# A change to a kernel

A Trainium2 kernel in raw Bass. Each change is traced through the code before it is run; then its result is given, and at the end why.

## The inputs

From the reference program:

~~~python
D_MODEL = 1024
BATCH = 1
SEQ = 512
DEPTH = 2
HEAD_DIM = 64
N_HEADS_A = 8
N_HEADS_B = 8
WIDTH_A = N_HEADS_A * HEAD_DIM
WIDTH_B = N_HEADS_B * HEAD_DIM
DILATED_CONFIGS = ((128, 1), (512, 4), (2048, 16))
SEG = 128
Q_BLOCK = 128
RET_HEADS = 4
RET_QK_DIM = D_MODEL // RET_HEADS
RET_V_DIM = 2 * D_MODEL // RET_HEADS
RET_CHUNK = 128
MLP_HIDDEN = 4 * D_MODEL
RMS_EPS = 1e-6
GN_EPS = 1e-6
EVEN_IN = 3 * WIDTH_A + 3 * WIDTH_B + N_HEADS_B
ODD_IN = 6 * D_MODEL
N_EVEN = (DEPTH + 1) // 2
N_ODD = DEPTH // 2
kernel_name = "hybrid_dilated_fox_retention_trunk"
_drawn_inputs = setup_inputs
def setup_inputs(seed: int = 0) -> dict:
    key = jax.random.key(seed)
    ks = jax.random.split(key, 12)
    f32 = jnp.float32
    out_scale = (2.0 * DEPTH) ** -0.5
    def dense(k, shape, fan_in, scale=1.0):
        return jax.random.normal(k, shape, f32) * (scale * fan_in ** -0.5)
    return {
        "x": jax.random.normal(ks[0], (BATCH, SEQ, D_MODEL), f32),
        "norm_mix_g": 1.0 + 0.02 * jax.random.normal(ks[1], (DEPTH, D_MODEL), f32),
        "norm_ffn_g": 1.0 + 0.02 * jax.random.normal(ks[2], (DEPTH, D_MODEL), f32),
        "even_w_in": dense(ks[3], (N_EVEN, D_MODEL, EVEN_IN), D_MODEL),
        "even_b_f": 2.0 + 0.5 * jax.random.normal(ks[4], (N_EVEN, N_HEADS_B), f32),
        "even_w_out": dense(ks[5], (N_EVEN, WIDTH_A + WIDTH_B, D_MODEL), WIDTH_A + WIDTH_B, out_scale),
        "odd_w_in": dense(ks[6], (N_ODD, D_MODEL, ODD_IN), D_MODEL),
        "odd_w_out": dense(ks[7], (N_ODD, 2 * D_MODEL, D_MODEL), 2 * D_MODEL, out_scale),
        "ffn_w_in": dense(ks[8], (DEPTH, D_MODEL, MLP_HIDDEN), D_MODEL),
        "ffn_w_out": dense(ks[9], (DEPTH, MLP_HIDDEN, D_MODEL), MLP_HIDDEN, out_scale),
        "final_g": 1.0 + 0.02 * jax.random.normal(ks[10], (D_MODEL,), f32),
    }
def setup_inputs(seed=0):
    import zlib
    import numpy as np
    out = dict(_drawn_inputs(seed))
    spreads = {}
    factors = {'norm_mix_g': 3.677, 'norm_ffn_g': 3.289, 'final_g': 2.927}
    for name, (base, spread) in spreads.items():
        noise = np.random.default_rng([zlib.crc32(name.encode()), seed]).standard_normal(out[name].shape)
        drawn = base * np.exp(spread * noise) if base else spread * noise
        out[name] = jnp.asarray(drawn.astype(out[name].dtype))
    for name, factor in factors.items():
        out[name] = (out[name] * factor).astype(out[name].dtype)
    return out
~~~

## The kernel

This version passes the check below. Parts that the changes do not touch are left out, as marked.

~~~python
from contextlib import ExitStack
import numpy as np
import concourse.bass as bass
from concourse import mybir
F32 = mybir.dt.float32
F32R = mybir.dt.float32r
BF16 = mybir.dt.bfloat16
ALU = mybir.AluOpType
ACT = mybir.ActivationFunctionType
P = 128
S = 512
D = 1024
TT = S // P
KT = D // P
HD = 64
# ... lines 16 to 20 left out
CHUNKS = HID // D
EPS = 1e-6
PASSES = ((0, 0), (0, 1), (1, 0))
# ... lines 24 to 31 left out
SECOND = ((A11, B11), (S1, T1), (A12, B21), (S4, B22), (S2, T2), (S3, T3), (A22, T4))
VALUES = (tuple(b for _, b in FIRST), tuple(b for _, b in SECOND))
PRODUCTS = ((0, True, (-1, 6), (-1, 2), (1, 0), False),
# ... lines 35 to 40 left out
W_SLOTS = 3
# ... lines 42 to 55 left out
USE = {key: n for n, key in enumerate(USES)}
PRODUCT_COUNT = {key: n for n, key in enumerate(k for k in USES if k[0] != "qk")}
SUM_COUNT = {section: 16 * n + 16 for n, section in enumerate(x for x in SECTIONS if x[0] != "qk")}
TILES = {}
# ... lines 60 to 77 left out
        _loads[load_tile(_key)] += 2 if _section[0] == "qk" else 1
# ... lines 79 to 84 left out
def token_tile(norm, i):
    return MLP_END_ORDER[i] if norm in (2, 4) else i
def ht_count(norm, i, b):
    if norm in (0, 2):
# ... lines 89 to 96 left out
def use_slot(use):
    return (use + 2) % W_SLOTS
def a_slot(g, i):
    return (7 * g + i) % A_SLOTS
def use_done(use, t=1):
    return 2 * PRODUCT_COUNT[USES[use]] + t + 1
def products_done(g, i, t=1):
    return use_done(second_use(g, i), t)
def added(g, i, t=1):
    return 14 * g + 2 * i + t + 1
# ... lines 107 to 113 left out
FIRST_X, FIRST_Z, FIRST_Y = 2, 0, 4
# ... lines 115 to 162 left out
def trunk(nc, x_in, norm_mix_g, norm_ffn_g, even_w_in, even_b_f, even_w_out, odd_w_in, odd_w_out,
# ... lines 164 to 167 left out
    out_tiles = out.rearrange("b (t p) d -> (b t) p d", p=P)
# ... lines 169 to 172 left out
    with ExitStack() as ctx:
        def sb(name, shape, dt=F32):
            return ctx.enter_context(nc.sbuf_tensor(name, shape, dt))
        def sem(name):
            return ctx.enter_context(nc.semaphore(name))
        w_slots = [sb(f"w{s}", [P, 2, 4, 512], F32R) for s in range(W_SLOTS)]
# ... lines 179 to 186 left out
        gain = sb("gain", [P, D])
# ... lines 188 to 194 left out
        h_f = nc.alloc_sbuf_tensor_at("h_f", [P, 16384], F32, offset=h_at)
# ... lines 196 to 202 left out
        ssum = sb("ssum", [P, 4])
        var = sb("var", [P, 4])
        rstd = sb("rstd", [P, 4])
# ... lines 206 to 215 left out
        k_lo = x_q[:, 2 * D:4 * D].rearrange("p (s h n) -> p s h n", s=2, h=2)
        ROWS = (slice(0, HD), slice(HD, P))
# ... lines 218 to 223 left out
        gate = arena[0:NFOX, 4096:6144].rearrange("p (s n) -> p s n", s=4)
        negc = o_sb[0:NFOX, :]
        causal = table[:, 0, 0:P]
        zeros = arena[:, 10496:10752].bitcast(BF16)
        xn = arena[:, 4096:6144].rearrange("p (s n) -> p s n", s=2)
        junk = arena[:, 6656:7680]
# ... lines 230 to 235 stand in the diff
        hf = arena[:, 4096:8192].rearrange("p (k n) -> p k n", k=8)
        a_ring = [arena_q[:, o:o + 2048].rearrange("p (a k n) -> p a k n", a=2, k=4) for o in (8192, 0, 2048)]
        s_tmp = gain[:, :].rearrange("p (k n) -> p k n", k=4)
        LOW, HIGH = slice(0, 256), slice(256, 512)
        H_BLOCK = {A11: 0, A12: 1, A22: 3, S1: 4, S4: 5, S2: 6, S3: 7}
        H_BLOCK_A21 = 2
        def a_blocks(stage):
            first, second = hf[:, 0:4], hf[:, 4:8]
            if stage == "out":
                return {"11": y_even[:, :, LOW], "12": y_odd[:, :, LOW], "21": y_even[:, :, HIGH], "22": y_odd[:, :, HIGH]}
# ... lines 246 to 248 left out
            if stage == 0:
                return {"11": first[:, :, LOW], "12": second[:, :, LOW], "21": first[:, :, HIGH], "22": second[:, :, HIGH]}
            return {"11": second[:, :, HIGH], "12": first[:, :, HIGH], "21": second[:, :, LOW], "22": first[:, :, LOW]}
# ... lines 252 to 255 left out
        def xn_of(norm):
            return (xn, xn_start, xn_end, xn_end, xn_end)[norm]
        def panel_part(s, a, k):
            return w_slots[PAIRS[s][k // 4]][:, a, k % 4, :]
        def panel_quarter(s, a, c):
            return w_slots[PAIRS[s][c // 2]][:, a, 2 * (c % 2):2 * (c % 2) + 2, :]
        def w_flat(slot, a, half):
            return w_slots[slot][:, a].rearrange("p k n -> p (k n)")[:, 1024 * half:1024 * half + 1024]
        def residual_part(i, t):
            rows, cols = PRODUCTS[i][4]
            return x[:, 2 * rows + t, 512 * cols:512 * cols + 512]
        def out_part_of(i, t):
            rows, cols = PRODUCTS[i][4]
# ... lines 269 to 286 left out
        y_sb = arena[:, 0:2048].rearrange("p (t n) -> p t n", t=TT)
        decay = (arena[:, 2048:2560], gain[:, 0:512])
# ... lines 289 to 293 left out
        rv_parts = [arena_q[:, o:o + 2048].rearrange("p (t n) -> p t n", t=TT) for o in (4096, 6144)]
        rv_f = arena[:, 6144:8192].rearrange("p (t n) -> p t n", t=TT)
        ATT_OFF = (0, 512, 896, 1152)
        QK_BANK = (2, 3, 0, 1)
        oT = [arena_r[:, 0:8, :], arena_r[:, 8:16, :]]
        bank = [ctx.enter_context(nc.psum_tensor(f"bank{i}", [P, 512], F32)) for i in range(8)]
# ... lines 300 to 306 left out
        x_landed = [sem(f"x_landed{t}") for t in range(TT)]
        ident_landed = sem("ident_landed")
        const_landed = sem("const_landed")
        wf_landed = sem("wf_landed")
        gain_landed = sem("gain_landed")
        first_gain = sem("first_gain")
        decay_landed = [sem(f"decay_landed{n}") for n in range(2)]
# ... lines 314 to 319 stand in the diff
        wf_hi = sem("wf_hi")
        wf_lo = sem("wf_lo")
        ss_ready = sem("ss_ready")
        var_ready = sem("var_ready")
        rstd_ready = sem("rstd_ready")
        xn_ready = sem("xn_ready")
        xnT_done = sem("xnT_done")
# ... lines 327 to 360 left out
        last_relu = sem("last_relu")
# ... lines 362 to 365 left out
        p_done = sem("p_done")
        p_added = sem("p_added")
# ... lines 368 to 396 left out
        out_saved = [sem(f"out_saved{i}") for i in range(2)]
        block = ctx.enter_context(nc.Block())
        @block.sync
        def _(sp):
            def load_x(t):
                sp.dma_start(x[:, t, :], x_tiles[t]).then_inc(x_landed[t], 16)
            def quarter(n, c, srcs):
                if n == 0:
                    pass
                else:
                    sp.wait_ge(lo_split, 4 * n + c - 3)
                for e, src in enumerate(srcs):
# ... lines 409 to 411 left out
                    sp.dma_start(dst, src).then_inc(raw_landed[c], 16)
# ... lines 413 to 428 left out
            sp.dma_start(gain[:, :], gains[0].to_broadcast([P, D])).then_inc(first_gain, 16)
            sp.dma_start(ident[:, :], c_ident).then_inc(ident_landed, 16)
            first = e_panel(0)
# ... lines 432 to 438 left out
            with nc.allow_non_contiguous_dma(reason="eight biases, one a partition"):
                for dst, src in ((causal, c_causal), (delta, c_delta), (lncount, c_lncount),
                                 (bias_f[:, :], even_b_f.rearrange("a f -> f a"))):
                    sp.dma_start(dst, src).then_inc(const_landed, 16)
# ... lines 443 to 446 left out
            sp.wait_ge(pv_done, NHEAD)
            for t in range(TT):
                load_x(t)
            def split_done(key, half):
                sp.wait_ge(m_lo, 2 * USE[key] + half + 1)
            def added_by(section, values, half):
                for value in values:
                    sp.wait_ge(t_made[value][half], SUM_COUNT[section])
            def tile_free(key, half):
                kind, n, part = key
                if (kind, n) == ("mlp", 0):
                    tile = load_tile(key)
                    if tile < 2:
                        sp.wait_ge(lo_split, 4 * (PAN_O - 1) + 2 * tile + half + 1)
                    else:
                        sp.wait_ge(job_done, JOB_O - 4)
# ... lines 463 to 470 left out
                elif part == (0 if kind == "qk" else B21):
# ... lines 472 to 475 left out
            def block_in(key):
# ... lines 477 to 479 left out
                for half in range(2):
                    tile_free(key, half)
                    dst = raws[tile][:, 1024 * half:1024 * half + 1024].rearrange("p (k n) -> p k n", k=2)
                    if kind == "qk":
                        r0 = 512 * k + 256 * half
                        for kk in range(2):
                            src = w_odd[r0 + P * kk:r0 + P * kk + P, 0:2 * D].rearrange("p (w n) -> p w n", w=2)
                            sp.dma_start(dst[:, kk].rearrange("p (w n) -> p w n", w=2),
                                         src[:, :, 256 * n:256 * n + 256]).then_inc(m_landed[2 * tile + half], 16)
                        continue
# ... lines 490 to 492 left out
                        w, r0, c0 = ffn_w_out[n // (2 * CHUNKS)], 1024 * (n // 2 % CHUNKS) + 512 * (1 - k), 512 * c
                    elif kind == "vg":
                        w, r0, c0 = w_odd, 512 * k, 2 * D + 2 * D * c + 512 * n
                    else:
                        w, r0, c0 = w_oout, 1024 * n + 512 * k, 512 * c
                    src = w[r0 + 256 * half:r0 + 256 * half + 256, c0:c0 + 512].rearrange("(k p) n -> p k n", p=P)
                    sp.dma_start(dst, src).then_inc(m_landed[2 * tile + half], 16)
# ... lines 500 to 512 stand in the diff
        def _(pe):
            def turn_xn(norm, t):
                pe.wait_ge(xn_ready, 4 * norm + t + 1)
                for b in range(2):
                    if t >= 2:
                        if norm >= 1:
                            pe.wait_ge(h_copied, 8 * (norm - 1) + 2 * (t - 2) + b + 1)
# ... lines 520 to 522 left out
                    for k in range(4):
                        mm = pe.transpose(dst[:, P * k:P * k + P],
                                          xn_of(norm)[:, t % 2, P * (4 * b + k):P * (4 * b + k) + P], ident[:, :])
                    mm.then_inc(xnT_done, 1)
            def first_stage(g, i):
                layer, use = g // CHUNKS, first_use(g, i)
                norm = 2 * layer + 1
                op, value = FIRST[i]
                first = (FIRST_X, FIRST_Z, FIRST_Y, FIRST_Y, FIRST_X, FIRST_X, FIRST_X)[i]
# ... lines 532 to 536 left out
                for b in range(2):
                    if i == 0:
                        if g == 0 and b == 1:
                            turn_xn(norm, 2)
                        if g % CHUNKS:
                            pe.wait_ge(last_relu, 2 * (g - 1) + b + 1)
# ... lines 543 to 547 left out
                    elif i == 1:
                        if g % CHUNKS:
                            pe.wait_ge(p_added, added(g - 1, 6, b))
# ... lines 551 to 554 left out
                    elif i == 2:
                        if g % CHUNKS:
                            pe.wait_ge(p_added, added(g - 1, 3, b))
# ... lines 558 to 565 left out
                    for m in range(2):
# ... lines 567 to 570 left out
                        for k in range(4):
                            if b == 0 and m == 0 and k % 2 == 0:
                                pe.wait_ge(m_lo, 2 * use + k // 2 + 1)
                            for n, (p, q) in enumerate(PASSES):
                                c = P * (2 * b + m)
                                mm = pe.matmul(bank[first + b][:, 256 * m:256 * m + 256],
                                               w_slots[use_slot(use)][:, p, k, c:c + P], h_ops[:, H_BLOCK[op], q, k, :],
                                               start=(i < 3 and m == 0 and k == 0 and n == 0),
                                               stop=(k == 3 and n == 2), skip_group_check=True)
                    mm.then_inc(p_done, 1)
            def second_stage(g, i, t, turned=None):
                first, starts, (dg, before), _, _, _ = PRODUCTS[i]
                use = second_use(g, i)
                if g % CHUNKS or dg == 0:
                    pe.wait_ge(p_added, added(g + dg, before, t))
# ... lines 586 to 591 left out
                if t == 0:
                    pe.wait_ge(a_lo, 7 * g + i + 1)
                for k in range(4):
                    if t == 0 and k % 2 == 0:
                        pe.wait_ge(m_lo, 2 * use + k // 2 + 1)
                    if turned == 0 and k == 2:
                        pe.wait_ge(p_added, added(g, 3))
# ... lines 599 to 608 stand in the diff
                    first_stage(g, i)
                for i in range(7):
                    for t in range(2):
                        if g == CHUNKS - 1 and i == 6:
                            second_stage(g, i, t, t)
                        else:
                            second_stage(g, i, t)
# ... lines 616 to 804 left out
            def w_ready(use, k):
                if k % 2 == 0:
                    pe.wait_ge(m_lo, 2 * use + k // 2 + 1)
            def qk_part(h, q, part, tokens, waits):
                use = USE["qk", h, part]
                first = QK_BANK[q]
# ... lines 811 to 822 left out
            def first_qk():
                pe.wait_ge(hT_lo, HT_BASE[2] + 4)
                for q in range(4):
                    if q == 0:
                        pe.wait_ge(last_relu, 2 * CHUNKS)
                    if q >= 2:
                        pe.wait_ge(p_added, added(CHUNKS - 1, 6, q - 2))
# ... lines 830 to 867 left out
            def value_gate(h, i, tiles=range(2)):
                op, value = FIRST[i]
                use = USE["vg", h, value]
                first = (2, 4, 0, 0, 2, 2, 2)[i]
                if h == 0 and op in (S1, S4, S2, S3):
                    pe.wait_ge(hs_lo, 4 + (S1, S4, S2, S3).index(op) + 1)
                for b in tiles:
# ... lines 875 to 890 left out
                    for k in range(4):
                        if b == 0:
                            w_ready(use, k)
                        for n, (p, q) in enumerate(PASSES):
                            mm = pe.matmul(bank[first + b][:, :], h_ops[:, H_BLOCK[op], p, k, P * b:P * b + P],
                                           w_slots[use_slot(use)][:, q, k, :],
                                           start=(i < 3 and k == 0 and n == 0), stop=(k == 3 and n == 2),
                                           skip_group_check=True)
                    mm.then_inc(p_done, 1)
# ... lines 900 to 923 left out
            def out_product(p, i, t):
                h = 2 * p + 1
                first, starts, (_, before) = OUT_BANK[i], PRODUCTS[i][1], PRODUCTS[i][2]
                use = USE["out", p, SECOND[i][1]]
# ... lines 928 to 957 left out
                mm.then_inc(p_done, 1)
# ... lines 959 to 984 left out
        def _(act):
            def split(n, c, slot, first_job=None):
# ... lines 987 to 989 left out
                nc.scalar.activation(panel_quarter(slot, 0, c), raw[:, c], ACT.Copy).then_inc(hi_split, 1)
            def square_sum(norm, t):
                if norm == 0:
                    act.wait_ge(x_landed[t], 16)
                elif norm == 1:
                    act.wait_ge(dev, DEV_O - (3 - t))
                elif norm == 3:
                    act.wait_ge(o_added, out_added(1, 3, t) if t < 2 else out_added(1, 6, t - 2))
                elif t < 2:
                    act.wait_ge(p_added, added(CHUNKS * (norm // 2) - 1, 4, t))
                else:
                    act.wait_ge(p_added, added(CHUNKS * (norm // 2) - 1, 6, t - 2))
                if norm >= 1 or t >= 1:
# ... lines 1003 to 1014 stand in the diff
                act.wait_ge(ss_ready, 16 + TT - 2)
# ... lines 1016 to 1021 stand in the diff
                    c = P * token_tile(norm, t)
                    nc.scalar.activation(hT[0][:, 4 * b:4 * b + 4, c:c + P],
                                         bank[4 + 2 * (t % 2) + b][:, :].rearrange("p (k n) -> p k n", k=4),
                                         ACT.Copy).then_inc(hT_hi, 1)
            def turned_hi(norm, t, b):
                tile = token_tile(norm, t)
                c = P * (tile % 2)
                nc.scalar.activation(h_ops[:, 2 * (tile // 2) + b, 0, :, c:c + P],
                                     bank[4 + 2 * (t % 2) + b][:, :].rearrange("p (k n) -> p k n", k=4),
                                     ACT.Copy).then_inc(hT_hi, 1)
            def h_parts(norm, t):
                for b in range(2):
                    act.wait_ge(xnT_done, 8 * norm + 2 * t + b + 1)
                    src = bank[4 + 2 * (t % 2) + b][:, :].rearrange("p (k n) -> p k n", k=4)
                    if norm == 2 or t < 2:
                        turned_hi(norm, t, b)
                    if norm == 3:
                        act.wait_ge(oa_lo, operand_count(1, 6))
                    nc.scalar.activation(f32_block(norm, t, b), src, ACT.Copy).then_inc(h_copied, 1)
            def h_sum_hi(norm, op):
                act.wait_ge(s_made, sums_of(norm) + (S1, S2, S4, S3).index(op) + 1)
                nc.scalar.activation(h_ops[:, H_BLOCK[op], 0], a_source("odd" if norm in (2, 3) else 0, op),
                                     ACT.Copy).then_inc(hs_hi, 1)
            def use_hi(key, half):
                use, tile = USE[key], use_tile(key)
                if use < W_SLOTS:
                    act.wait_ge(job_done, JOB_O - 4 * (use == 0))
                else:
                    act.wait_ge(*used(use - W_SLOTS))
# ... lines 1051 to 1054 left out
                nc.scalar.activation(w_flat(use_slot(use), 0, half), raws[tile][:, 1024 * half:1024 * half + 1024],
                                     ACT.Copy).then_inc(m_hi, 1)
# ... lines 1057 to 1064 left out
            def part_copy(g, n, b):
                act.wait_ge(p_done, use_done(first_use(g, (0, 2, 3)[n]), b))
# ... lines 1067 to 1073 left out
                nc.scalar.activation(hidden_part(j, b, tokens), pair_of(first, b), ACT.Copy).then_inc(part_copied[n], 1)
# ... lines 1075 to 1078 left out
            def relu_last(g, b):
                act.wait_ge(p_done, use_done(first_use(g, 6), b))
                if g % CHUNKS == 0:
                    act.wait_ge(hs_lo, 8 * (g // CHUNKS) + 4)
                nc.scalar.activation(hidden_part(0, b, HIGH), pair_of(FIRST_X, b), ACT.Relu).then_inc(last_relu, 1)
            def square(g, n):
# ... lines 1085 to 1087 left out
                else:
                    act.wait_ge(last_relu, 2 * g + 2)
                nc.scalar.activation(block, block, ACT.Square).then_inc(m_square, 1)
            def operand_hi(g, i):
                op = SECOND[i][0]
                if i >= A_SLOTS:
                    act.wait_ge(p_done, products_done(g, i - A_SLOTS))
                elif g % CHUNKS:
                    act.wait_ge(p_done, products_done(g - 1, i + 7 - A_SLOTS))
# ... lines 1097 to 1100 left out
                nc.scalar.activation(a_ring[a_slot(g, i)][:, 0], a_source(1, op), ACT.Copy).then_inc(a_hi, 1)
            def mlp(g):
# ... lines 1103 to 1155 left out
                elif g < CHUNKS:
                    use_hi_both(("qk", 0, 0))
                    square_sum(2, 0)
                    square_sum(2, 1)
                    use_hi(("qk", 0, 1), 0)
                    h_parts(2, 0)
                    use_hi(("qk", 0, 1), 1)
                    h_parts(2, 1)
                    square_sum(2, 2)
                    square_sum(2, 3)
                    h_parts(2, 2)
                    h_parts(2, 3)
                else:
                    square_sum(4, 0)
# ... lines 1170 to 1176 stand in the diff
                    square_sum(norm, 0)
                    square_sum(norm, 1)
                h_parts(norm, 0)
                if norm == 1:
                    square_sum(norm, 2)
                    h_parts(norm, 1)
                    square_sum(norm, 3)
                    w_hi_both(stage, 1)
                    w_hi(stage, 2, 0)
                else:
                    h_parts(norm, 1)
                    square_sum(norm, 2)
                    w_hi_both(stage, 1)
                    square_sum(norm, 3)
                    w_hi(stage, 2, 0)
                h_parts(norm, 2)
# ... lines 1193 to 1195 left out
                h_parts(norm, 3)
# ... lines 1197 to 1199 left out
            square_sum(0, 0)
# ... lines 1201 to 1203 left out
            square_sum(0, 1)
# ... lines 1205 to 1212 left out
            nc.scalar.activation(wf_stack[:, :, 0:32].rearrange("p k (a n) -> p k a n", a=4),
                                 wf.rearrange("p k (a n) -> p k a n", a=1).to_broadcast([P, KT, 4, NFOX]),
                                 ACT.Copy).then_inc(wf_hi, 1)
            def exps(h, tbs):
                for tb in tbs:
# ... lines 1218 to 1222 left out
                    nc.scalar.activation(v, v, ACT.Exp, bias=negmax[:, h % 2, c:c + 1], scale=-1.0,
                                         accum_out=den[:, pair % 2, k:k + 1]).then_inc(prob_ready, 1)
            def output_hi(pair):
                act.wait_ge(oT_done, pair + 1)
                nc.scalar.activation(oT[0][:, pair, :], bank[7][:, :], ACT.Copy).then_inc(oT_hi, 1)
            def copy_turned(g, u):
                act.wait_ge(ptT_done, 3 * g + u + 1)
                o, n = OFF[UNITS[u][0]], (512, 384, 384)[u]
                nc.scalar.activation(probT[:, o:o + n], bank[4 + (3 * g + u) % 2][:, 0:n],
                                     ACT.Copy).then_inc(pt_s, 1)
# ... lines 1233 to 1240 left out
            for n, (kind, i) in enumerate(E_PANELS):
                for q in range(4):
# ... lines 1243 to 1247 left out
                    if kind == "v":
                        act.wait_ge(job_done, j + 1)
                        if i == 0:
                            act.wait_ge(xn_ready, 2)
                        if i == 1:
                            act.wait_ge(pv_done, 8)
                        nc.scalar.activation(v_sb[:, q, :], bank[e_bank(j)][:, :], ACT.Copy).then_inc(aev, 1)
                    if kind == "qk":
# ... lines 1256 to 1260 left out
                        for head, own in enumerate(ROWS):
                            if which == 0:
                                last = nc.scalar.activation(q_stack[own, st, head, :], src[own, :], ACT.Copy,
                                                            scale=HD ** -0.5)
# ... lines 1265 to 1270 left out
                if n == 0:
# ... lines 1272 to 1275 left out
                    nc.scalar.activation(gate[:, 2, :], gate[:, 1, :], ACT.Exp, scale=-1.0).then_inc(gate_exp, 1)
# ... lines 1277 to 1284 left out
            def r_qk_hi(h, q):
                act.wait_ge(qk_done, 4 * h + q + 1)
                src = bank[QK_BANK[q]]
                nc.scalar.activation(rq_parts[:, 0, q // 2, q % 2, :], src[:, :], ACT.Copy).then_inc(qk_hi, 1)
            def r_att_hi(h, s):
                o, n = ATT_OFF[s], S - P * s
                act.wait_ge(att_prod, 4 * h + s + 1)
                nc.scalar.activation(att_parts[:, 0, o:o + n], att_tmp[:, s % 2, 0:n], ACT.Copy).then_inc(att_hi, 1)
            def r_scale(h, t):
# ... lines 1294 to 1296 left out
                nc.scalar.activation(y_sb[:, t, :], y_sb[:, t, :], ACT.Copy,
                                     scale=gn_rstd[:, t:t + 1]).then_inc(y_ready, 1)
            def turned_copy(h, n):
# ... lines 1300 to 1305 left out
                nc.scalar.activation(dst, src, ACT.Copy).then_inc(y_copied, 1)
            def out_operand_hi(p, i):
# ... lines 1308 to 1314 left out
                else:
                    act.wait_ge(p_done, use_done(USE["out", p, SECOND[i - 3][1]]))
# ... lines 1317 to 1320 left out
                nc.scalar.activation(out_ring[i % 3][0], a_source("out", op), ACT.Copy).then_inc(oa_hi, 1)
            def third_part_hi():
                act.wait_ge(third_made, 1)
                act.wait_ge(qk_done, 4 * RH)
                nc.scalar.activation(h_ops[:, H_BLOCK_A21, 0], third_tmp, ACT.Copy).then_inc(third_hi, 1)
            def vg_copy(h, n, b):
                act.wait_ge(p_done, use_done(USE["vg", h, FIRST[(0, 2, 3)[n]][1]], b))
# ... lines 1328 to 1333 left out
                dst, first = ((rv_f[:, b, :], 2), (y_sb[:, 2 + b, :], 0), (y_sb[:, b, :], 0))[n]
                nc.scalar.activation(dst, bank[first + b][:, :], ACT.Copy).then_inc(vg_copied[n], 1)
            def r_v_hi(h, t):
# ... lines 1337 to 1339 left out
                else:
                    act.wait_ge(p_done, use_done(USE["vg", h, T4], t - 2))
                    src = bank[t][:, :]
                nc.scalar.activation(rv_parts[0][:, t, :], src, ACT.Copy).then_inc(v_hi, 1)
# ... lines 1344 to 1410 left out
            def r_out(p):
# ... lines 1412 to 1426 left out
                for i in range(4, 7):
                    if (p, i) != (1, 5):
                        out_operand_hi(p, i)
                    if (p, i) == (1, 6):
                        square_sum(3, 0)
                    use_hi_both(weights[i])
                if p == 0:
                    use_hi_both(("qk", 2, 0))
                    use_hi_both(("qk", 2, 1))
                else:
                    square_sum(3, 1)
# ... lines 1438 to 1443 left out
            for g in range(CHUNKS, 2 * CHUNKS):
                mlp(g)
        @block.vector
        def _(dve):
            def split(n, c, slot):
                dve.wait_ge(hi_split, 4 * n + c + 1)
                nc.vector.tensor_tensor(panel_quarter(slot, 1, c), raw[:, c], panel_quarter(slot, 0, c).bitcast(F32),
# ... lines 1451 to 1460 stand in the diff
                if t == 0:
                    if norm:
                        dve.wait_ge(gain_landed, 16 * norm)
                    else:
                        dve.wait_ge(first_gain, 16)
# ... lines 1466 to 1478 stand in the diff
                    c = P * token_tile(norm, t)
                    hi = hT[0][:, 4 * b:4 * b + 4, c:c + P].bitcast(F32)
                    nc.vector.tensor_tensor(hT[1][:, 4 * b:4 * b + 4, c:c + P],
                                            bank[4 + 2 * (t % 2) + b][:, :].rearrange("p (k n) -> p k n", k=4),
                                            hi, ALU.subtract).then_inc(hT_lo, 1)
            def h_parts(norm, t, blocks=range(2)):
                for b in blocks:
                    if norm == 2 or t < 2 or b == 1:
                        dve.wait_ge(h_copied, 8 * (norm - 1) + 2 * t + b + 1)
                        dve.wait_ge(hT_hi, ht_count(norm, t, b))
                        tile = token_tile(norm, t)
                        block, c = 2 * (tile // 2) + b, P * (tile % 2)
                        nc.vector.tensor_tensor(h_ops[:, block, 1, :, c:c + P], f32_block(norm, t, b),
                                                h_ops[:, block, 0, :, c:c + P].bitcast(F32),
                                                ALU.subtract).then_inc(hT_lo, 1)
            def residual(parity, f, t, jobs_done):
                dve.wait_ge(job_done, jobs_done)
                v = x[:, t, 512 * f:512 * f + 512]
                nc.vector.tensor_tensor(v, bank[parity][:, :], v, ALU.add).then_inc(dev, 1)
            def use_lo(key, half):
                use = USE[key]
                dve.wait_ge(m_hi, 2 * use + half + 1)
                nc.vector.tensor_tensor(w_flat(use_slot(use), 1, half),
                                        raws[use_tile(key)][:, 1024 * half:1024 * half + 1024],
                                        w_flat(use_slot(use), 0, half).bitcast(F32), ALU.subtract).then_inc(m_lo, 1)
            def use_lo_both(key):
                use_lo(key, 0)
                use_lo(key, 1)
# ... lines 1507 to 1530 left out
            def logits(h, u):
# ... lines 1532 to 1542 left out
                for tb in UNITS[u]:
# ... lines 1544 to 1546 left out
                    nc.vector.tensor_tensor_reduce(
                        out=prob[:, h % 2, OFF[tb]:OFF[tb] + n], in0=bank[2 + (3 * h + u) % 2][:, col:col + n],
                        in1=tab, scale=-1.0, scalar=BIG, op0=ALU.add, op1=ALU.min,
                        accum_out=negmax[:, h % 2, c:c + 1]).then_inc(logit_ready, 1)
# ... lines 1551 to 1555 left out
            def normalise(pair):
# ... lines 1557 to 1565 left out
                nc.vector.tensor_tensor(o_sb.rearrange("p (k n) -> p k n", k=8),
                                        bank[6][:, :].rearrange("p (k n) -> p k n", k=8),
                                        rden[:, :].rearrange("p (k o) -> p k o", o=1).to_broadcast([P, 8, HD]),
                                        ALU.mult).then_inc(o_norm, 1)
# ... lines 1570 to 1583 left out
            for n, (kind, i) in enumerate(E_PANELS):
# ... lines 1585 to 1622 left out
                if n == 0:
                    dve.wait_ge(gate_low, 1)
                    nc.vector.scalar_tensor_tensor(out=gate[:, 0, :], in0=bank[GATE_JOB % 2][0:NFOX, :],
                                                   scalar=bias_f[:, 0:1], in1=gate[:, 2, :], op0=ALU.add,
                                                   op1=ALU.add).then_inc(dev, 1)
                    dve.wait_ge(dev, 1)
                    nc.vector.scalar_tensor_tensor(out=gate[:, 1, :], in0=gate[:, 0, :], scalar=-1.0, in1=gate[:, 0, :],
                                                   op0=ALU.mult, op1=ALU.max).then_inc(gate_abs, 1)
# ... lines 1631 to 1635 left out
            def operand_sum(stage, count, which):
# ... lines 1637 to 1642 left out
                elif which == S4:
                    dve.wait_ge(s_made, count + 2)
                    nc.vector.tensor_tensor(a["12"], a["12"], s_tmp, ALU.add).then_inc(s_made, 1)
# ... lines 1646 to 1648 left out
            def h_sum(norm, which):
                if which == S1:
                    dve.wait_ge(h_copied, 8 * norm)
                    dve.wait_ge(xn_ready, 4 * norm + 4)
# ... lines 1653 to 1659 left out
            def hidden_sum(g, n, b):
# ... lines 1661 to 1663 left out
                dve.wait_ge(p_done, use_done(first_use(g, (1, 4, 5)[n]), b))
                v = hidden_part(j, b, tokens)
                nc.vector.tensor_tensor(v, v, pair_of(other, b), ALU.add if n == 0 else ALU.subtract).then_inc(h_summed, 1)
# ... lines 1667 to 1685 left out
            def add_product(g, i, t):
                dg, before = PRODUCTS[i][3]
                if g + dg >= 0:
                    dve.wait_ge(p_added, added(g + dg, before, t))
                dve.wait_ge(p_done, products_done(g, i, t))
                v = residual_part(i, t)
                product = bank[PRODUCTS[i][0] + t][:, :]
                if PRODUCTS[i][5]:
                    nc.vector.tensor_tensor(v, v, product, ALU.subtract).then_inc(p_added, 1)
                else:
                    nc.vector.tensor_tensor(v, product, v, ALU.add).then_inc(p_added, 1)
# ... lines 1697 to 1699 left out
            def mlp(g):
# ... lines 1701 to 1752 left out
                add_product(g, 1, 0)
                w_lo(stage + 1, 3, 1)
                add_product(g, 1, 1)
                operand_lo(g, 4)
                w_lo_both(stage + 1, 4)
                add_product(g, 2, 0)
                add_product(g, 2, 1)
                operand_lo(g, 5)
                w_lo_both(stage + 1, 5)
                add_product(g, 3, 0)
                add_product(g, 3, 1)
                add_product(g, 4, 0)
                operand_lo(g, 6)
                add_product(g, 4, 1)
                w_lo_both(stage + 1, 6)
                if not last:
                    w_lo(stage + 2, 0, 0)
                    add_product(g, 5, 0)
                    w_lo(stage + 2, 0, 1)
                    add_product(g, 5, 1)
                    w_lo_both(stage + 2, 1)
                    return
                norm = 2 if g < CHUNKS else 4
                if norm == 2:
                    use_lo(("qk", 0, 0), 0)
                variance(norm, 0)
                add_product(g, 5, 0)
                normed(norm, 0)
# ... lines 1781 to 1805 stand in the diff
                dve.wait_ge(qk_hi, 4 * h + q + 1)
                src = bank[QK_BANK[q]]
                hi, lo = (rq_parts[:, a, q // 2, q % 2, :] for a in range(2))
                nc.vector.tensor_tensor(lo, src[:, :], hi.bitcast(F32), ALU.subtract).then_inc(qk_lo, 1)
            def att_product(h, s):
                n = S - P * s
                if s == 0:
# ... lines 1813 to 1822 left out
                nc.vector.tensor_tensor(att_tmp[:, s % 2, 0:n], bank[s % 2][:, 0:n], decay[h % 2][:, 0:n],
                                        ALU.mult).then_inc(att_prod, 1)
# ... lines 1825 to 1829 left out
            def r_norm(h):
# ... lines 1831 to 1840 left out
                for t in range(4):
# ... lines 1842 to 1848 left out
                    nc.vector.tensor_scalar(gn_var[:, t:t + 1], gn_mv[:, t, 1:2], EPS, None, ALU.add).then_inc(gn_v, 1)
# ... lines 1850 to 1852 left out
                    nc.vector.scalar_tensor_tensor(out=y_sb[:, t, :], in0=bank[4 + t][:, :], scalar=gn_mv[:, t, 0:1],
                                                   in1=y_sb[:, t, :], op0=ALU.subtract,
                                                   op1=ALU.mult).then_inc(y_part, 1)
# ... lines 1856 to 1859 left out
            def out_spread(h, n):
# ... lines 1861 to 1864 left out
                nc.vector.tensor_scalar(gn_var[:, t:t + 1], gn_mv[:, t, 1:2], EPS, None, ALU.add).then_inc(gn_v, 1)
            def out_gated(h, n):
                t = value_order(h)[n]
                dve.wait_ge(g_ready, 4 * h + 4)
                nc.vector.scalar_tensor_tensor(out=y_sb[:, t, :], in0=bank[4 + t][:, :], scalar=gn_mv[:, t, 0:1],
                                               in1=y_sb[:, t, :], op0=ALU.subtract,
                                               op1=ALU.mult).then_inc(y_part, 1)
            def out_sum(p, which):
# ... lines 1873 to 1880 left out
                elif which == S4:
                    dve.wait_ge(os_made, 4 * p + 2)
                    dve.wait_ge(oa_lo, 7 * p + 3)
                    nc.vector.tensor_tensor(a["12"], a["12"], s_tmp, ALU.add).then_inc(os_made, 1)
# ... lines 1885 to 1900 left out
            def out_add(p, i, t):
# ... lines 1902 to 1904 left out
                dve.wait_ge(p_done, use_done(USE["out", p, SECOND[i][1]], t))
# ... lines 1906 to 1908 left out
                else:
                    nc.vector.tensor_tensor(v, product, v, ALU.add).then_inc(o_added, 1)
            def vg_sum(h, n, b):
                dve.wait_ge(vg_copied[(0, 2, 1)[n]], 2 * h + b + 1)
                dve.wait_ge(p_done, use_done(USE["vg", h, FIRST[(1, 4, 5)[n]][1]], b))
                v, first = ((rv_f[:, b, :], 4), (y_sb[:, b, :], 2), (y_sb[:, 2 + b, :], 2))[n]
# ... lines 1915 to 2076 left out
        def _(pool):
            nc.gpsimd.memset(arena[:, 10496:10752], 0.0).then_inc(zeros_made, 1)
            nc.gpsimd.memset(half_neg[:, :], -0.5).then_inc(half_made, 1)
            def load_gain(norm):
                pool.wait_ge(xn_ready, 4 * norm)
# ... lines 2082 to 2085 left out
                pool.dma_start(gain[:, :], gains[norm].to_broadcast([P, D])).then_inc(gain_landed, 16)
            def inv_std(norm, tiles=range(TT)):
                for t in tiles:
                    pool.wait_ge(var_ready, 4 * norm + t + 1)
                    nc.gpsimd.tensor_tensor(rstd[:, t:t + 1], var[:, t:t + 1], half_neg[:, :],
                                            ALU.pow).then_inc(rstd_ready, 1)
# ... lines 2092 to 2097 left out
            for h in range(8):
# ... lines 2099 to 2102 left out
                nc.gpsimd.tensor_scalar(table[:, h % 2, :], delta, -(2.0 ** -(h + 1)), None,
                                        ALU.mult).then_inc(table_tmp, 1)
                pool.wait_ge(table_tmp, h + 1)
                nc.gpsimd.tensor_tensor(table[:, h % 2, :], table[:, h % 2, :], lncount,
                                        ALU.add).then_inc(table_ready, 1)
# ... lines 2108 to 2115 left out
            def add_tile(value, half, dst, src):
                part = slice(1024 * half, 1024 * half + 1024)
                pool.dma_start(raws[dst][:, part], raws[src][:, part], accum_op=ALU.add).then_inc(t_made[value][half], 16)
            def weight_sum(kind, n, value):
                first, third, second, fourth = TILES[kind, n]
# ... lines 2121 to 2137 left out
            def weight_sums(layer):
                norm, first = 2 * layer + 1, 2 * CHUNKS * layer
# ... lines 2140 to 2156 left out
            pool.wait_ge(p_done, products_done(CHUNKS - 1, 5))
# ... lines 2158 to 2216 left out
~~~

## The check

Each version is built for the chip and then run in the instruction-level simulator with its race detector on. The run must end, and the outputs must be finite and agree with the reference within bounds. A version can fail by a data race, a semaphore race, a deadlock, NaN or inf, wrong values, a read of memory that it has not written, or a refusal by the build. The simulator fills memory that was never written with NaN and refuses most reads of bytes that still belong to an earlier tile. The race detector takes semaphore waits and drains, with what follows from them, as order. Queue order serves between TensorE's matmuls and transposes, except in the row-tile case below; on another engine it does not order a compute instruction's write after an earlier compute instruction's read, whatever the distance. It also counts as data races, when nothing orders them, two engines on one PSUM bank and 32-partition quadrant, reads included; two matmuls from different row tiles of one tiling mode into one bank and quadrant; and two Pool instructions in which different Q7 cores both read or both write the same 16 partitions, the cores being counted from each operand's start partition. A wait on an engine's compute instruction covers its earlier compute instructions. Most reads of SBUF or PSUM bytes last written under another tensor's name are refused, padding included.

## Change 1, to the kernel above

~~~diff
--- before.py
+++ after.py
@@ -230,6 +230,8 @@
         xn_start = h_f[:, 4096:6144].rearrange("p (s n) -> p s n", s=2)
         junk_start = arena[:, 8192:9216]
         xn_end = h_f[:, 12288:14336].rearrange("p (s n) -> p s n", s=2)
+        xn_last = h_f[:, 8192:10240].rearrange("p (s n) -> p s n", s=2)
+        gain_last = h_f[:, 10240:10752]
         junk_end = h_f[:, 14336:15360]
         raw = raw_tiles[:, 0:2, :].rearrange("p i (c e n) -> p (i c) e n", c=2, e=2)
         raws = [raw_tiles[:, i, :] for i in range(4)]
@@ -314,6 +316,13 @@
         consts_made = sem("consts_made")
         half_made = sem("half_made")
         half_square = sem("half_square")
+        last_part = sem("last_part")
+        base_added = sem("base_added")
+        last_added = sem("last_added")
+        gain_scaled = sem("gain_scaled")
+        half_scaled = [sem(f"half_scaled{n}") for n in range(3)]
+        tile_scaled = sem("tile_scaled")
+        last_half = sem("last_half")
         sum_joined = sem("sum_joined")
         zeros_made = sem("zeros_made")
         k_zeros = sem("k_zeros")
@@ -500,13 +509,13 @@
             for section in SECTIONS:
                 for part in loads_of(*section):
                     block_in((*section, part))
-            for t in range(TT - 1):
+            for t in range(2):
                 sp.wait_ge(xn_ready, 16 + t + 1)
-                sp.dma_start(out_tiles[token_tile(4, t)], xn_end[:, t % 2, :]).then_inc(out_saved[t % 2], 16)
-            for f in range(2):
-                half = slice(512 * f, 512 * f + 512)
-                sp.wait_ge(xn_ready, 16 + TT + f)
-                sp.dma_start(out_tiles[token_tile(4, TT - 1)][:, half], xn_end[:, 1, half]).then_inc(out_saved[1], 16)
+                sp.dma_start(out_tiles[token_tile(4, t)], xn_end[:, t, :]).then_inc(out_saved[t], 16)
+            sp.wait_ge(tile_scaled, 2)
+            sp.dma_start(out_tiles[token_tile(4, 2)], xn_last[:, 0, :]).then_inc(out_saved[0], 16)
+            sp.wait_ge(xn_ready, 16 + 3)
+            sp.dma_start(out_tiles[token_tile(4, TT - 1)][:, 0:512], xn_last[:, 1, 0:512]).then_inc(out_saved[1], 16)
             sp.wait_ge(out_saved[0], 16 * 2)
             sp.wait_ge(out_saved[1], 16 * 3)
         @block.tensor
@@ -599,10 +608,22 @@
                         turn_xn(2, 0)
                     elif turned == 1 and k == 0:
                         turn_xn(2, 1)
+                    if (g, i, t) == (2 * CHUNKS - 1, 6, 1):
+                        continue
                     for n, (a, b) in enumerate(PASSES):
                         mm = pe.matmul(bank[first + t][:, :], a_ring[a_slot(g, i)][:, a, k, P * t:P * t + P],
                                        w_slots[use_slot(use)][:, b, k, :],
                                        start=(starts and k == 0 and n == 0), stop=(k == 3 and n == 2), skip_group_check=True)
+                if (g, i, t) == (2 * CHUNKS - 1, 6, 1):
+                    pe.wait_ge(last_relu, 2 * g + 2)
+                    for f, cols in enumerate((LOW, HIGH)):
+                        for k in range(4):
+                            for n, (a, b) in enumerate(PASSES):
+                                mm = pe.matmul(bank[FIRST_X + f][:, 0:256], a_ring[a_slot(g, i)][:, a, k, P * t:P * t + P],
+                                               w_slots[use_slot(use)][:, b, k, cols],
+                                               start=(k == 0 and n == 0), stop=(k == 3 and n == 2))
+                        if cols == LOW:
+                            mm.then_inc(last_part, 1)
                 mm.then_inc(p_done, 1)
             def mlp(g):
                 for i in range(7):
@@ -1003,12 +1024,8 @@
                     act.wait_ge(ss_ready, 4 * norm + t)
                 dump = (junk, junk_start, junk_end, junk_end, junk_end)[norm]
                 tile = token_tile(norm, t)
-                if norm == 4 and t >= 2:
+                if norm == 4 and t == 2:
                     act.wait_ge(half_square, 1)
-                if norm == 4 and t == TT - 1:
-                    nc.scalar.activation(dump[:, 0:512], x[:, tile, 0:512], ACT.Square,
-                                         accum_out=ssum[:, t:t + 1]).then_inc(ss_ready, 1)
-                    return
                 nc.scalar.activation(dump, x[:, tile, :], ACT.Square, accum_out=ssum[:, t:t + 1]).then_inc(ss_ready, 1)
             def half_sum():
                 act.wait_ge(p_added, added(2 * CHUNKS - 1, 5))
@@ -1016,6 +1033,23 @@
                 act.wait_ge(var_ready, 17)
                 nc.scalar.activation(junk_end[:, 512:D], x[:, token_tile(4, TT - 1), 512:D], ACT.Square,
                                      accum_out=ssum[:, 0:1]).then_inc(half_square, 1)
+            def last_square(cols):
+                tile, low = token_tile(4, TT - 1), cols == LOW
+                act.wait_ge(ss_ready, 16 + TT - 1)
+                if low:
+                    act.wait_ge(last_added, 1)
+                    act.wait_ge(var_ready, 18)
+                else:
+                    act.wait_ge(p_added, added(2 * CHUNKS - 1, 6))
+                done = nc.scalar.activation(junk_end[:, cols], x[:, tile, cols], ACT.Square,
+                                            accum_out=ssum[:, 1:2] if low else ssum[:, TT - 1:TT])
+                done.then_inc(half_square if low else ss_ready, 1)
+            def scaled_half(t, half):
+                act.wait_ge(half_scaled[half if t == 2 else 2], 1)
+                act.wait_ge(rstd_ready, 16 + t + 1)
+                c = slice(512 * half, 512 * half + 512)
+                nc.scalar.activation(xn_last[:, t - 2, c], xn_last[:, t - 2, c], ACT.Copy,
+                                     scale=rstd[:, t:t + 1]).then_inc(tile_scaled if t == 2 else last_half, 1)
             def hT_parts(norm, t):
                 for b in range(2):
                     act.wait_ge(xnT_done, 8 * norm + 2 * t + b + 1)
@@ -1170,7 +1204,13 @@
                     square_sum(4, 1)
                     half_sum()
                     square_sum(4, 2)
-                    square_sum(4, 3)
+                    last_square(LOW)
+                    scaled_half(2, 1)
+                    last_square(HIGH)
+                    scaled_half(2, 0)
+                    scaled_half(3, 1)
+                    act.wait_ge(last_half, 1)
+                    act.dma_start(out_tiles[token_tile(4, TT - 1)][:, 512:D], xn_last[:, 1, 512:D]).then_inc(out_saved[1], 16)
             def norm_tiles(norm):
                 stage = 2 * CHUNKS * (norm // 2)
                 if norm == 1:
@@ -1451,10 +1491,6 @@
                                         ALU.subtract).then_inc(lo_split, 1)
             def variance(norm, t):
                 dve.wait_ge(ss_ready, 4 * norm + t + 1)
-                if norm == 4 and t == TT - 1:
-                    nc.vector.tensor_tensor(ssum[:, t:t + 1], ssum[:, t:t + 1], ssum[:, 0:1],
-                                            ALU.add).then_inc(sum_joined, 1)
-                    dve.wait_ge(sum_joined, 1)
                 nc.vector.tensor_scalar(var[:, t:t + 1], ssum[:, t:t + 1], 1.0 / D, EPS, ALU.mult,
                                         ALU.add).then_inc(var_ready, 1)
             def normed(norm, t):
@@ -1466,13 +1502,49 @@
                 dve.wait_ge(rstd_ready, 4 * norm + t + 1)
                 if norm < 4 and t >= 2:
                     dve.wait_ge(xnT_done, 8 * norm + 2 * (t - 2) + 2)
-                if norm == 4 and t >= 2:
-                    dve.wait_ge(out_saved[t % 2], 16)
-                halves = 2 if norm == 4 and t == TT - 1 else 1
-                for f in range(halves):
-                    c = slice(f * D // halves, (f + 1) * D // halves)
-                    nc.vector.scalar_tensor_tensor(out=xn_of(norm)[:, t % 2, c], in0=x[:, token_tile(norm, t), c], scalar=rstd[:, t:t + 1],
-                                                   in1=gain[:, c], op0=ALU.mult, op1=ALU.mult).then_inc(xn_ready, 1)
+                nc.vector.scalar_tensor_tensor(out=xn_of(norm)[:, t % 2, :], in0=x[:, token_tile(norm, t), :], scalar=rstd[:, t:t + 1],
+                                               in1=gain[:, :], op0=ALU.mult, op1=ALU.mult).then_inc(xn_ready, 1)
+            def scale_half(t, half):
+                c = slice(512 * half, 512 * half + 512)
+                if half == 0:
+                    dve.wait_ge(p_added, added(2 * CHUNKS - 1, 6, 0))
+                else:
+                    dve.wait_ge(p_added, added(2 * CHUNKS - 1, 5, t - 2))
+                nc.vector.scalar_tensor_tensor(out=xn_last[:, t - 2, c], in0=x[:, token_tile(4, t), c],
+                                               scalar=1.0 if t == 2 else D ** 0.5, in1=gain[:, c], op0=ALU.mult,
+                                               op1=ALU.mult).then_inc(half_scaled[half if t == 2 else 2], 1)
+            def last_gain():
+                nc.vector.tensor_scalar(gain_last, gain[:, 0:512], D ** 0.5, None, ALU.mult).then_inc(gain_scaled, 1)
+            def last_base():
+                g = 2 * CHUNKS - 1
+                dve.wait_ge(p_done, products_done(g, 5, 1))
+                v = residual_part(6, 1)
+                nc.vector.tensor_tensor(v, bank[PRODUCTS[6][0] + 1][:, :], v, ALU.add).then_inc(base_added, 1)
+            def last_add(cols):
+                g = 2 * CHUNKS - 1
+                if cols == LOW:
+                    dve.wait_ge(base_added, 1)
+                    dve.wait_ge(last_part, 1)
+                else:
+                    dve.wait_ge(p_done, products_done(g, 6))
+                v, low = x[:, token_tile(4, TT - 1), cols], cols == LOW
+                nc.vector.tensor_tensor(v, bank[FIRST_X + (not low)][:, 0:256], v, ALU.add
+                                        ).then_inc(last_added if low else p_added, 1)
+            def last_variance(final):
+                if not final:
+                    dve.wait_ge(half_square, 2)
+                    nc.vector.scalar_tensor_tensor(out=ssum[:, 0:1], in0=ssum[:, 0:1], scalar=D * EPS, in1=ssum[:, 1:2],
+                                                   op0=ALU.add, op1=ALU.add).then_inc(sum_joined, 1)
+                    return
+                dve.wait_ge(sum_joined, 1)
+                dve.wait_ge(ss_ready, 16 + TT)
+                nc.vector.tensor_tensor(var[:, TT - 1:TT], ssum[:, TT - 1:TT], ssum[:, 0:1], ALU.add).then_inc(var_ready, 1)
+            def last_normed():
+                dve.wait_ge(gain_scaled, 1)
+                dve.wait_ge(rstd_ready, 16 + TT)
+                nc.vector.scalar_tensor_tensor(out=xn_last[:, 1, 0:512], in0=x[:, token_tile(4, TT - 1), 0:512],
+                                               scalar=rstd[:, TT - 1:TT], in1=gain_last, op0=ALU.mult,
+                                               op1=ALU.mult).then_inc(xn_ready, 1)
             def hT_parts(norm, t):
                 for b in range(2):
                     dve.wait_ge(hT_hi, ht_count(norm, t, b))
@@ -1781,25 +1853,33 @@
                 variance(norm, 1)
                 add_product(g, 5, 1)
                 normed(norm, 1)
-                if norm == 2:
-                    h_parts(2, 0)
-                    use_lo(("qk", 0, 0), 1)
+                if norm == 4:
+                    last_base()
+                    scale_half(2, 1)
+                    scale_half(3, 1)
+                    add_product(g, 6, 0)
+                    scale_half(2, 0)
+                    last_gain()
+                    last_add(LOW)
+                    variance(4, 2)
+                    last_variance(False)
+                    last_add(HIGH)
+                    last_variance(True)
+                    last_normed()
+                    return
+                h_parts(2, 0)
+                use_lo(("qk", 0, 0), 1)
                 add_product(g, 6, 0)
-                if norm == 2:
-                    h_parts(2, 1)
-                    use_lo(("qk", 0, 1), 0)
-                else:
-                    variance(norm, 2)
+                h_parts(2, 1)
+                use_lo(("qk", 0, 1), 0)
                 add_product(g, 6, 1)
-                if norm == 2:
-                    use_lo(("qk", 0, 1), 1)
-                    variance(norm, 2)
+                use_lo(("qk", 0, 1), 1)
+                variance(norm, 2)
                 normed(norm, 2)
                 variance(norm, 3)
                 normed(norm, 3)
-                if norm == 2:
-                    h_parts(2, 2)
-                    h_parts(2, 3)
+                h_parts(2, 2)
+                h_parts(2, 3)
             for g in range(CHUNKS):
                 mlp(g)
             def r_qk_lo(h, q):
~~~

### Trace

1. Hunks in order.
- `xn_last = h_f[:, 8192:10240]` and `gain_last = h_f[:, 10240:10752]` are new views.
- Nine semaphores are added: `last_part`, `base_added`, `last_added`, `gain_scaled`, three `half_scaled`, `tile_scaled`, `last_half`.
- SP: tiles 0 and 1 leave from `xn_end`, tile 2 and the first half of tile 3 from `xn_last`.
- PE: product (2*CHUNKS-1, 6, t=1) goes to banks 2 and 3, 256 columns each.
- ACT: `square_sum` loses its t=3 case. `last_square`, `scaled_half` and an ACT-issued DMA are added.
- DVE: `variance` and `normed` lose their norm-4 special cases. `scale_half`, `last_gain`, `last_base`, `last_add`, `last_variance` and `last_normed` are added, and the tail of `mlp` is reordered.

2. Space. `h_ops` blocks are 2*4*256 = 2048 words. So `xn_last` is block 4 (S1), `gain_last` lies in block 5 (S4), `xn_end` is block 6 and `junk_end` is in block 7. No two overlap: 8192..10240, 10240..10752, 12288..14336, 14336..15360. All four are written and read through `h_f`, so no read crosses a tensor name.

3. Can DVE overwrite blocks 4 and 5 while PE still reads them? `scale_half(2, 1)` waits `added(2*CHUNKS-1, 5, 0)`, which follows p_done of product 5. PE issues all seven `first_stage` calls before any second-stage product, and a wait on a PE instruction covers its earlier ones. The last `h_ops` reads are therefore over; `last_gain` comes later on DVE with the same wait behind it.

4. PE hunk. For t=1 the k loop only passes `continue`; the `m_lo` and `a_lo` waits belong to t=0. Then `pe.wait_ge(last_relu, 2 * g + 2)` covers both ACT reads of banks 2 and 3. Does a second-stage product own those banks? `first_stage` i=0 (FIRST_X=2) is printed waiting only on `last_relu`, while i=1 (banks 0,1) waits product 6 and i=2 (banks 4,5) waits product 3; `first_qk` treats bank 2 the same way. Banks 2 and 3 are free. Each starts its own group with k=0, n=0, which the Trainium skill's PSUM page says clears the bits of that bank, so stale first-stage data is overwritten. The output is 256 fp32, inside one bank. The earlier groups there ended with stop at k=3, n=2.

5. Counts. LOW's last matmul increments `last_part`; HIGH's last increments `p_done` once, as before. `products_done(g, 6)` keeps its value. DVE gives p_added 14g+13 for (6,0) and 14g+14 in `last_add(HIGH)`, matching `added(g, 6)`.

6. What does bank 1 hold for `last_base`? Product 6 formerly continued in bank `PRODUCTS[6][0] + 1`. Its table row is left out, as are its start flag and sign flag. `first_stage` i=1 shows that product 6 is in banks 0,1, and product 0's row shows bank 0 with start True. A Winograd chain accumulates A11·B11, S2·T2, S3·T3, then A22·T4 there, so adding the partial after `products_done(g, 5, 1)` and the last product separately gives the same sum if the unseen flags are False. The printed code does not contradict this. PE no longer writes bank 1 afterwards. At t=0 it writes bank 0, a different bank.

7. `last_base` lacks the p_added wait of `add_product`. Could the previous chunk's write of this x half be unordered? `first_stage` i=1 waits `added(g - 1, 6, b)` for b=1, long before product 5, whose p_done is awaited. Other products of this g into that half: product 0's row targets (1,0), and t=0,1 of the norm are complete after product 4, so rows 1 finish early and product 6 alone owns (0,0). That ordering holds.

8. `last_add(LOW)` waits `base_added` 1 and `last_part` 1, reads bank 2 cols 0:256 and adds to x cols 0:256. PE is then writing bank 3: another bank. `last_add(HIGH)` waits p_done, reads bank 3 and adds x cols 256:512, with the `base_added` wait already passed on DVE. ACT's LOW square reads x 0:256, disjoint.

9. Squares. `half_sum` puts columns 512:D in ssum 0 after var_ready 17. `square_sum(4, 2)` waits ss_ready 18, half_square 1 and added (6,0), then gives 19. `last_square(LOW)` waits 19, last_added 1, var_ready 18, so the whole-row junk write is complete and ssum 1 is no longer needed. `last_square(HIGH)` writes ssum 3 and disjoint junk columns; it gives ss_ready 20. half_square's two increments are ordered through ss_ready 19.

10. Arithmetic. ssum0 + D*EPS + ssum1 is formed in place after half_square 2; `last_variance(True)` waits sum_joined 1 and ss_ready 20, then adds ssum3. This is D times (mean + EPS), so its power -0.5 lacks a factor sqrt(D). `gain_last` and `scale_half(3, 1)` supply D ** 0.5. Tile t=2 keeps the 1/D variance and uses 1.0. Both right.

11. Deadlock trial. DVE: (6,0) add, scale, gain, LOW add (needs PE only), variance 2 (ss_ready 19), then half_square 2. ACT reaches LOW needing last_added, already given. ACT `scaled_half(2, 1)` needs rstd_ready 19 from var_ready 19, given before DVE blocks. ACT HIGH needs p_added, from `last_add(HIGH)`, which needs PE. DVE then needs ss_ready 20. Pool gives rstd 20 after var_ready 20. No cycle appears.

12. `scaled_half` waits: (2,1) on half_scaled[1], (2,0) on [0], (3,1) on [2] and rstd_ready 20. The scalar is a [P,1] AP on ACT Copy, a form used by `r_scale`. `last_normed` waits gain_scaled and rstd_ready 20; that chain includes `last_added` and p_added, so both x quarters are visible. It raises xn_ready from 18 to 19.

13. Stores. SP waits xn_ready 17, 18, `tile_scaled` 2, xn_ready 19. ACT waits last_half 1 before its DMA. out_saved[0] totals 32; out_saved[1] totals 16+16+16 = 48 across SP and ACT, and only the full total is awaited, so mixed issuers are harmless. The removed `out_saved` 16 waits guarded slot reuse in `xn_end`, which is no longer reused.

14. Norm 2 path: the new straight sequence equals the old norm-2 branches one for one. For norms below 4 `halves` was 1, so `normed` is unchanged.

15. Weighing. No data race, semaphore race or cycle was found, and every new byte has a prior writer. The riskiest new access is the read of bank 1 by `last_base`, closed for order by `products_done(g, 5, 1)`; its sign and start flags are unseen, leaving a small chance of wrong values. The semaphores' total with the nine cannot be formed. The forecast is a pass.

Verdict before the run: it passes the check (chance of passing: 85 in 100).

### Result

The version passed the check.

## Why change 1 passed

A near version failed with a data race:

~~~text
PsumBankConflict: PSUM bank conflict (core 0): DVE READ(bank1) and the earlier PE WRITE(bank1) both use PSUM bank 1, partitions 0-31, and nothing orders them: the earlier instruction is PE instruction #7258 and engine DVE is only synchronized with PE instructions through #7246.
Prior Instruction I-9166 :  PE Matmult out=[dt.float32@bank1_set+256:[[512, 128], [1, 256]]] in=[dt.float32r@w1_set+1792:[[4096, 128], [1, 256]], dt.float32r@arena_q_50_set+1920:[[10752, 128], [1, 128]]] start_tensor_calc=False stop_tensor_calc=True tile_size=(128, 128) tile_position=(0, 0)  update:S[p_done]++1
[cut]
~~~

From that version to this one (the hunks that bear on the fault; one other is left out):

~~~diff
--- before.py
+++ after.py
@@ -615,10 +616,11 @@
                                        start=(starts and k == 0 and n == 0), stop=(k == 3 and n == 2), skip_group_check=True)
                 if (g, i, t) == (2 * CHUNKS - 1, 6, 1):
-                    for cols in (LOW, HIGH):
+                    pe.wait_ge(last_relu, 2 * g + 2)
+                    for f, cols in enumerate((LOW, HIGH)):
                         for k in range(4):
                             for n, (a, b) in enumerate(PASSES):
-                                mm = pe.matmul(bank[first + t][:, cols], a_ring[a_slot(g, i)][:, a, k, P * t:P * t + P],
+                                mm = pe.matmul(bank[FIRST_X + f][:, 0:256], a_ring[a_slot(g, i)][:, a, k, P * t:P * t + P],
                                                w_slots[use_slot(use)][:, b, k, cols],
-                                               start=False, stop=(k == 3 and n == 2), skip_group_check=True)
+                                               start=(k == 0 and n == 0), stop=(k == 3 and n == 2))
                         if cols == LOW:
                             mm.then_inc(last_part, 1)
@@ -1514,13 +1516,18 @@
             def last_gain():
                 nc.vector.tensor_scalar(gain_last, gain[:, 0:512], D ** 0.5, None, ALU.mult).then_inc(gain_scaled, 1)
+            def last_base():
+                g = 2 * CHUNKS - 1
+                dve.wait_ge(p_done, products_done(g, 5, 1))
+                v = residual_part(6, 1)
+                nc.vector.tensor_tensor(v, bank[PRODUCTS[6][0] + 1][:, :], v, ALU.add).then_inc(base_added, 1)
             def last_add(cols):
                 g = 2 * CHUNKS - 1
                 if cols == LOW:
-                    dve.wait_ge(p_added, added(g, 5, 1))
+                    dve.wait_ge(base_added, 1)
                     dve.wait_ge(last_part, 1)
                 else:
                     dve.wait_ge(p_done, products_done(g, 6))
                 v, low = x[:, token_tile(4, TT - 1), cols], cols == LOW
-                nc.vector.tensor_tensor(v, bank[PRODUCTS[6][0] + 1][:, cols], v, ALU.add
+                nc.vector.tensor_tensor(v, bank[FIRST_X + (not low)][:, 0:256], v, ALU.add
                                         ).then_inc(last_added if low else p_added, 1)
             def last_variance(final):
@@ -1848,4 +1855,5 @@
                 normed(norm, 1)
                 if norm == 4:
+                    last_base()
                     scale_half(2, 1)
                     scale_half(3, 1)
~~~

The weak place is the last product of the final norm's last tile (`token_tile(4, TT - 1)`), where the DVE adds the first 256 columns while the PE still computes the other 256. The lines that keep it right are `bank[FIRST_X + f][:, 0:256]` in the matmul and `bank[FIRST_X + (not low)][:, 0:256]` in `last_add`: LOW uses bank 2, HIGH bank 3.

The near version wrote both halves to `bank[first + t][:, cols]`, which is bank 1. Its `last_add(LOW)` waited for `added(g, 5, 1)` and `last_part`, and neither covers HIGH's matmuls. The message shows this: the PE write is at `bank1_set+256` and updates `p_done`, so it is HIGH's last matmul. DVE is synchronised through #7246, and #7258 is 12 later, the 4 times 3 matmuls of HIGH. Disjoint columns do not help. The deciding rule, in the message and the Trainium skill's PSUM page, is that two engines on one bank and quadrant must be ordered.

Moving banks splits the sum, so `last_base` adds the running partial from bank 1 after `products_done(g, 5, 1)`, and nothing on the PE writes that bank later. The fresh groups start with `start=(k == 0 and n == 0)`, and `pe.wait_ge(last_relu, 2 * g + 2)` puts them after the last ReLU reads of banks 2 and 3.

On a chip. No chip run of this version is shown, and a pass in the simulator leaves that open.

The trace in hindsight. The forecast was right. Step 8 decided it: LOW is read from bank 2 while the PE writes bank 3. Steps 4 and 6 support it with the `last_relu` wait and the bank 1 partial. 

Recounted: nine semaphores, `p_added` 14g+13 and 14g+14, `ss_ready` 19 and 20, `xn_ready` 19, `out_saved` 32 and 48 all agree with the code.

Step 6 rested on product 6's left-out start and sign flags, step 7 on its left-out target block, and step 4 on left-out waits of `first_stage`. The pass settles the flags and target for the result, and that the nine semaphores build. The trace named no second fault.

To carry over. When a final matmul is cut by columns so that another engine can read the first part early, check that the parts lie in different PSUM banks. If the banks move, check that the old partial sum is added once and that the new banks start their own groups after their last readers.
